# A change to a kernel

A Trainium2 kernel in Tile. Each change is traced through the code before it is run; then its result is given, and at the end why.

## The inputs

From the reference program:

~~~python
D_MODEL = 1024
BATCH = 1
SEQ = 512
DEPTH = 2
DEC_BATCH = 8
DEC_SEQ = 1
PAST_LEN = 2048
PAGE_SIZE = 128
N_A_LAYERS = DEPTH // 2
N_B_LAYERS = DEPTH - N_A_LAYERS
POOL_WINDOWS = (2, 4, 8, 16)
N_POOL_GROUPS = len(POOL_WINDOWS)
POOL_GROUP = D_MODEL // N_POOL_GROUPS
POOL_BUF = max(POOL_WINDOWS) - 1
N_HEADS = 16
N_KV = 4
HPG = N_HEADS // N_KV
HEAD_DIM = D_MODEL // N_HEADS
ROT_DIM = HEAD_DIM // 4
ROPE_THETA = 500000.0
L_CMP = 32
STRIDE = 16
CMP_PARTS = L_CMP // STRIDE
CMP_HIDDEN = 2 * HEAD_DIM
L_SEL = 64
SEL_RATIO = L_SEL // STRIDE
N_SEL = 16
WINDOW = 512
N_BRANCH = 3
D_FF = 4 * D_MODEL
NSA_QBLOCK = 32
RMS_EPS = 1e-6
NEG_INF = -1e30
FORCE_SCORE = 1e9
kernel_name = 'yoco_pool_nsa_step'
_drawn_inputs = setup_inputs
def setup_inputs(seed: int = 0) -> dict:
    key = jax.random.key(seed)
    ks = jax.random.split(key, 24)
    f32 = jnp.float32
    n_pages = PAST_LEN // PAGE_SIZE
    n_used = DEC_BATCH * n_pages
    n_pool = n_used + max(1, n_used // 4)
    win_buf = min(WINDOW, PAST_LEN)
    def nrm(k, shape, s=1.0):
        return jax.random.normal(k, shape, f32) * s
    page_table = jax.random.permutation(ks[6], n_pool)[:n_used].reshape(DEC_BATCH, n_pages).astype(jnp.int32)
    return {
        'x_prompt': nrm(ks[0], (BATCH, SEQ, D_MODEL)),
        'x_sample': nrm(ks[1], (DEC_BATCH, DEC_SEQ, D_MODEL)),
        'state_pool': nrm(ks[2], (N_A_LAYERS, DEC_BATCH, POOL_BUF, D_MODEL)),
        'cache_cmp_kv': nrm(ks[3], (n_pool, PAGE_SIZE, 2, N_KV, HEAD_DIM)),
        'cache_sel_kv': nrm(ks[4], (n_pool, PAGE_SIZE, 2, N_KV, HEAD_DIM)),
        'state_win_kv': nrm(ks[5], (DEC_BATCH, win_buf, 2, N_KV, HEAD_DIM)),
        'page_table': page_table,
        'norm_mix': 1.0 + nrm(ks[7], (DEPTH, D_MODEL), 0.05),
        'norm_ffn': 1.0 + nrm(ks[8], (DEPTH, D_MODEL), 0.05),
        'pool_w': nrm(ks[9], (N_A_LAYERS, N_POOL_GROUPS, POOL_GROUP, POOL_GROUP), POOL_GROUP ** -0.5),
        'pool_scale': 1.0 + nrm(ks[10], (N_A_LAYERS, D_MODEL), 0.1),
        'w_qg': nrm(ks[11], (N_B_LAYERS, D_MODEL, N_HEADS * HEAD_DIM + N_HEADS * N_BRANCH), D_MODEL ** -0.5),
        'w_o': nrm(ks[12], (N_B_LAYERS, N_HEADS * HEAD_DIM, D_MODEL), (N_HEADS * HEAD_DIM) ** -0.5),
        'norm_kv': 1.0 + nrm(ks[13], (D_MODEL,), 0.05),
        'w_kv': nrm(ks[14], (D_MODEL, N_BRANCH * 2 * N_KV * HEAD_DIM), D_MODEL ** -0.5),
        'cmp_pe': nrm(ks[15], (L_CMP, 2, HEAD_DIM), 0.1),
        'cmp_w1': nrm(ks[16], (2, L_CMP, HEAD_DIM, CMP_HIDDEN), (L_CMP * HEAD_DIM) ** -0.5),
        'cmp_w2': nrm(ks[17], (2, CMP_HIDDEN, HEAD_DIM), CMP_HIDDEN ** -0.5),
        'mlp_up': nrm(ks[18], (DEPTH, D_MODEL, D_FF), D_MODEL ** -0.5),
        'mlp_down': nrm(ks[19], (DEPTH, D_FF, D_MODEL), D_FF ** -0.5),
        'norm_final': 1.0 + nrm(ks[20], (D_MODEL,), 0.05),
    }
def setup_inputs(seed=0):
    import zlib
    import numpy as np
    out = dict(_drawn_inputs(seed))
    spreads = {}
    factors = {'cache_sel_kv': 3.282, 'cmp_pe': 3.359}
    for name, (base, spread) in spreads.items():
        noise = np.random.default_rng([zlib.crc32(name.encode()), seed]).standard_normal(out[name].shape)
        drawn = base * np.exp(spread * noise) if base else spread * noise
        out[name] = __import__('jax').numpy.asarray(drawn.astype(out[name].dtype))
    for name, factor in factors.items():
        out[name] = (out[name] * factor).astype(out[name].dtype)
    return out
~~~

## The kernel

This version passes the check below. Parts that the changes do not touch are left out, as marked.

~~~python
import concourse.bass as bass
import concourse.tile as tile
from concourse import mybir
from concourse.bass import ds
F32 = mybir.dt.float32
F32R = mybir.dt.float32r
BF16 = mybir.dt.bfloat16
I32 = mybir.dt.int32
AF = mybir.ActivationFunctionType
OP = mybir.AluOpType
AX = mybir.AxisListType
PSUM = bass.MemoryType.PSUM
P = 128
T = 512
DB = 8
NT = T + DB
NH = NT // 2
CT = 8
NPAGE = 16
# ... lines 20 to 23 left out
PERIOD, LATE, FIRST, SPREAD = 21.92, 87.71, 0, 0.90
BIAS = {"s0": 126.8, "s1": 1530.0, "s2": 706.1, "max0": 625.0, "max1": 112.7, "max2": -147.8, "exp0": 1016.1,
# ... lines 26 to 29 left out
        "v1EF": 190.6, "v1AB": -23.7, "v0AB": -663.7, "oh": -100.4, "ot": 429.9, "hi": 803.5, "lo": 144.1,
        "key": 1513.1, "top": 1424.0, "val": 3.2, "wt": -28.0, "soft": 213.6}
# ... lines 32 to 34 left out
KV_ORDER = (0, 1, 3, 2, 4, 5, 6, 7, 8, 9, 10, 13, 11, 12, 14, 15, 17, 19, 16, 20, 18)
# ... lines 36 to 43 left out
class Op:
    def __init__(self, eng, cost, run, after=(), bufs=(), due=1e9, lag=0.2, bias=0.0):
        self.bias = bias
        self.eng, self.cost, self.run, self.due, self.lag = eng, cost, run, due, lag
        self.after, self.bufs, self.end = [o for o in after if o], bufs, None
        for b in bufs:
            b.users.append(self)
def emit(ops, rings, taken=()):
    for o in reversed(ops):
        for p in o.after:
            p.due = min(p.due, o.due - o.cost - p.lag)
# ... lines 55 to 60 left out
    for q in queue.values():
        q.sort(key=lambda o: o.due - o.cost + o.bias)
    free = {e: 0.0 for e in queue}
    now = 0.0
    def start(o):
        t = now
        for p in o.after:
            if p.end is None:
# ... lines 69 to 71 left out
        for b in o.bufs:
            old = turns[b.kind]
            if b in old:
                continue
            x = len(old) + want.get(b.kind, 0) - rings[b.kind]
            want[b.kind] = want.get(b.kind, 0) + 1
            if x >= 0:
                for u in old[x].users:
                    if u.end is None:
# ... lines 81 to 83 left out
    while any(queue.values()):
        soon = []
        for e, q in queue.items():
# ... lines 87 to 90 left out
            for o in q:
                t = start(o)
                if t is None:
# ... lines 94 to 109 left out
class Job:
    after = None
    def __init__(self, pe=None, post=None, prep=None, loads=(), hook=None, free_prep=None, free_pe=None, bar=False):
        self.pe, self.post, self.prep, self.loads, self.hook, self.bar = pe, post, prep, loads, hook, bar
        self.free_prep, self.free_pe = free_prep or {}, free_pe or {}
def trunk(tc, a, o):
    nc = tc.nc
    a_in = a
    V, S, G, TE = nc.vector, nc.scalar, nc.gpsimd, nc.tensor
    pools = {}
    def pool(key, bufs=1, **kw):
        cm = tc.tile_pool(name=key, bufs=bufs, reuse_waits="tile", **kw)
        pools[key] = (cm, cm.__enter__())
        return pools[key][1]
    def close(*keys):
        for key in keys:
            pools.pop(key)[0].__exit__(None, None, None)
# ... lines 127 to 129 left out
    wp = pool("wp")
# ... lines 131 to 135 left out
    sums = [hd.tile([P, 16, 128], F32, name=f"sums{i}") for i in range(12)]
# ... lines 137 to 142 left out
    w2 = con.tile([P, 2, 2, 64], F32, name="w2")
# ... lines 144 to 155 left out
    def lo_of(out, x, hi):
        V.tensor_tensor(out, x, hi.bitcast(F32), op=OP.subtract)
    class W:
        def __init__(self, src, kt=8, m=128, hi=None, lo=None, home=lambda: (wp, 2)):
            self.src, self.kt, self.m, self.hi, self.lo, self.home = src, kt, m, hi, lo, home
        def load(self):
            self.raw = wp.tile([P, 8, 128], F32, name="wraw", bufs=3)
            nc.sync.dma_start(self.raw[:, 0:self.kt, 0:self.m], self.src)
        def parts(self):
            return [x[:, 0:self.kt, 0:self.m] for x in (self.raw, self.hi, self.lo)]
        def high(self):
            if self.hi is None:
                p, n = self.home()
                self.hi = p.tile([P, 8, 128], F32R, name="whi", bufs=n)
                self.lo = p.tile([P, 8, 128], F32R, name="wlo", bufs=n)
            raw, hi, _ = self.parts()
            S.activation(hi, raw, AF.Copy)
        def low(self):
            raw, hi, lo = self.parts()
            lo_of(lo, raw, hi)
        def split(self):
            self.high()
            self.low()
    def gemm(ps, w, xs, koff=0, m=128, cols=(0, 1)):
        n = len(xs)
        for k, (xh, xl) in enumerate(xs):
            for wt, x in ((w.hi, xh), (w.hi, xl), (w.lo, xh)):
                for i in cols:
                    TE.matmul(ps[0:m, i, 0:NH], wt[:, koff + k, 0:m], x[:, i * NH:(i + 1) * NH],
                              start=(k == 0 and wt is w.hi and x is xh), stop=(k == n - 1 and wt is w.lo))
    jobs = []
    room = {"w": 2, "craw": 4, "kvs": 0, "w2": 0}
    def run(js, ahead=1, done=0):
        n = len(js)
        queue = {k: [(i, f) for i, j in enumerate(js) for c, f in j.loads if c == k] for k in room}
        issued = {k: 0 for k in room}
        def pump():
            for k in room:
                q = queue[k]
                while issued[k] < len(q) and room[k] > 0:
                    q[issued[k]][1]()
                    issued[k] += 1
                    room[k] -= 1
        with_prep = [i for i, j in enumerate(js) if j.prep]
        bars = [i for i, j in enumerate(js) if j.bar]
        def preps(i):
# ... lines 202 to 209 stand in the diff
                done += 1
                for c, m in js[k].free_prep.items():
                    room[c] += m
                pump()
        late = {}
        pump()
        preps(-1)
        for i in range(n + 8):
            for f in late.pop(i, ()):
                f()
            if i >= n:
                continue
            j = js[i]
            if j.hook:
                for d in sorted(late):
                    for f in late.pop(d):
                        f()
                j.hook()
            pump()
            if j.pe:
                j.pe()
            if j.after:
                j.after()
            if j.post:
                for d, f in enumerate(j.post if isinstance(j.post, list) else [j.post]):
                    if f:
                        late.setdefault(i + 1 + d, []).insert(0, f)
            for k, m in j.free_pe.items():
                room[k] += m
            pump()
            preps(i)
    def view(ps):
        return ps[:, :, 0:NH]
    def tmp(name="tmp"):
        return st["tmp"].tile([P, NT], F32, name="tmp", bufs=2)
    st = {}
    def sq_acc(ct, rows=None):
# ... lines 247 to 249 left out
        q = tmp()
        S.activation(q, h[:, ct], AF.Square)
        V.tensor_add(accn, accn, q)
    def inv_rms(ps):
        S.preload_act_table_set(SETS)
        for i in range(2):
            sl = slice(i * NH, (i + 1) * NH)
            S.activation(rn[:, sl], ps[i][:, 0:NH], AF.Ln, bias=eps[:, 0:1])
            S.activation(rn[:, sl], rn[:, sl], AF.Exp, scale=-0.5)
    def norm_job(emit=lambda: None):
        box = {}
        def pe():
            for i in range(2):
                box[i] = st["aux"]()
                TE.matmul(box[i][:, 0:NH], onesm, accn[:, i * NH:(i + 1) * NH], start=True, stop=True)
# ... lines 265 to 267 left out
        return Job(pe=pe, post=post)
    def scaled(gi, ct):
        S.activation(xn[:, ct, 0], h[:, ct], AF.Copy, scale=gv[:, gi, ct:ct + 1])
        V.scalar_tensor_tensor(xn[:, ct, 1], h[:, ct], gv[:, gi, ct:ct + 1], xn[:, ct, 0].bitcast(F32), op0=OP.mult, op1=OP.subtract)
# ... lines 272 to 279 left out
    st["tmp"] = pa
# ... lines 281 to 291 left out
    def pe_bias(e):
        box = {}
        def pe():
            box["ps"] = pp.tile([P, 512], F32, name="aux", bufs=2)
            for p in range(2):
                for r in range(8):
                    TE.matmul(box["ps"][:, 0:1], w1u[e, p].raw[:, r], pe_sb[:, e, p, r:r + 1],
# ... lines 299 to 301 left out
        if e == 1:
            return Job(pe=pe, post=post, loads=[("craw", load_w1v)])
        return Job(pe=pe, post=post, loads=[("w", w1u[e, p].load) for p in range(2)], free_pe={"w": 2})
    def split_w1(e):
        for p in range(2):
            u = w1u[e, p]
            u.hi, u.lo = w1hi[:, 8 * p:8 * p + 8], w1lo[:, 8 * p:8 * p + 8]
            u.split()
        if e == 1:
            d = w1u[e, 0]
            V.tensor_tensor(d.raw, d.raw, w1u[e, 1].raw, op=OP.subtract)
            d.hi, d.lo = (pools["pf"][1].tile([P, 8, 128], F32R, name=f"wd{x}") for x in range(2))
            d.split()
# ... lines 315 to 318 left out
    def first_loads():
# ... lines 320 to 324 left out
        nc.sync.dma_start(w2, a["w2"])
        room["w"] += 1
    count = {"craw": 0, "chi": 0}
    def cmp_job(b, e, rq):
        box = cmpbox.setdefault((b, e), {})
        part = {}
        def load(c):
            p, bufs = (pools["pu"][1], 1) if e == 0 and b % 2 and c else (pa, 3)
            r = box["raw", c] = p.tile([P, 8, 8, 32], F32, name="craw", bufs=bufs)
            for i, pg in enumerate(pages(b * NPAGE + c * 8, 8)):
# ... lines 335 to 337 left out
        def prep():
            p = pools["pu"][1] if e == 0 and rq % 2 else pa
            hi = p.tile([P, 2, NPAGE, 32], F32R, name="chi", bufs=1)
            lo = p.tile([P, 2, NPAGE, 32], F32R, name="clo", bufs=1)
            for c in range(2):
                src = box["raw", c][:, :, 2 * rq:2 * rq + 2]
                hv = hi.rearrange("p r i s -> p i r s")[:, 8 * c:8 * c + 8]
                lv = lo.rearrange("p r i s -> p i r s")[:, 8 * c:8 * c + 8]
                S.activation(hv, src, AF.Copy)
                lo_of(lv, src, hv)
            part["hi"] = hi.rearrange("p r i s -> p r (i s)")
            part["lo"] = lo.rearrange("p r i s -> p r (i s)")
        def pe():
            if rq == 0:
                box["ps"] = pp.tile([P, 512], F32, name="hid", bufs=2)
            for r in range(2):
                for p in range(2):
                    wk = 8 * p + 2 * rq + r
                    for wt, x in ((w1hi, part["hi"]), (w1hi, part["lo"]), (w1lo, part["hi"])):
                        TE.matmul(box["ps"][:, 0:508], wt[:, wk], x[:, r, 4 * p:4 * p + 508],
                                  start=(rq == 0 and r == 0 and p == 0 and wt is w1hi and x is part["hi"]),
                                  stop=(rq == 3 and r == 1 and p == 1 and wt is w1lo))
# ... lines 360 to 364 left out
        def prep_pairs():
# ... lines 366 to 368 left out
            d = tmp()[:, 0:512].rearrange("p (r i s) -> p i r s", r=2, i=NPAGE)
            y = [pools["pf"][1].tile([P, 2, NPAGE, 16], F32R, name=n) for n in ("dhi", "dlo")]
            for c in range(2):
# ... lines 372 to 376 left out
                V.tensor_tensor(d[:, i], src[:, :, 0:4:2], src[:, :, 1:4:2], op=OP.subtract)
# ... lines 378 to 380 left out
            part["x"] = [t.rearrange("p r z i s -> p r z (i s)") for t in x]
            part["d"] = [t.rearrange("p r i s -> p r (i s)") for t in y]
        def pe_pairs():
            if rq == 0:
                box["ps"] = [pp.tile([P, 512], F32, name="hid", bufs=2) for _ in range(2)]
            (xh, xl), (dh, dl) = part["x"], part["d"]
            wd = w1u[1, 0]
            for r in range(2):
                k = 2 * rq + r
                for n, (out, wh, wl, h_, l_) in enumerate((
                        (box["ps"][0][:, 0:256], w1hi[:, k], w1lo[:, k], xh[:, r, 1], xl[:, r, 1]),
                        (box["ps"][0][:, 256:512], w1hi[:, 8 + k], w1lo[:, 8 + k], xh[:, r, 0], xl[:, r, 0]),
                        (box["ps"][1][:, 0:256], wd.hi[:, k], wd.lo[:, k], dh[:, r], dl[:, r]))):
                    for m, (wt, x) in enumerate(((wh, h_), (wh, l_), (wl, h_))):
                        TE.matmul(out, wt, x, start=(k == 0 and m == 0 and n != 1), stop=(k == 7 and m == 2),
                                  skip_group_check=True)
        def sum_pairs():
            o1, o2, m = box["ps"][0][:, 0:256], box["ps"][0][:, 256:512], box["ps"][1][:, 0:256]
            t, u = tmp(), tmp()
# ... lines 400 to 409 left out
        loads = [] if rq else [("craw", lambda: load(0)), ("craw", lambda: load(1))]
# ... lines 411 to 413 left out
        if e == 1:
            return Job(pe=pe_pairs, post=[sum_pairs, gelu_pairs] if rq == 3 else None, prep=prep_pairs, loads=loads, free_prep=frees)
        return Job(pe=pe, post=post, prep=prep, loads=loads, free_prep=frees)
    cmpbox = {}
    def cmp_finish(b, e):
        box = cmpbox[b, e]
        def pe():
            ps = pp.tile([P, 512], F32, name="aux", bufs=2)
            box["ps2"] = ps.rearrange("p (g n) -> p g n", g=4)
            for gh in range(2):
                TE.matmul(box["ps2"][64 * gh:64 * gh + 64, 0:2, 0:127], w2[:, e, 0], box["h"][:, 2 * gh:2 * gh + 2, 0:127],
                          start=True, stop=True, skip_group_check=True)
# ... lines 426 to 432 left out
        out = [Job(pe=pe, post=post)]
        if e == 1:
            def pe2():
                box["ps3"] = pp.tile([P, 512], F32, name="aux", bufs=2)
                for gl in range(2):
                    TE.transpose(box["ps3"][0:127, gl * 128:gl * 128 + 128], box["t"][:, gl, 0:127], ident)
            def post2():
                V.tensor_copy(cV[0:127, b, :], box["ps3"][0:127, 0:256])
            out.append(Job(pe=pe2, post=post2))
# ... lines 442 to 453 left out
    def take(n):
        out = []
        while n and fill:
            j = fill.pop(0)
            if isinstance(j, list):
# ... lines 459 to 465 left out
    up = pu.tile([P, CT, 16], F32, name="up")
    first_sq = []
    def first_norm():
        box = {}
        def pe():
            box["ps"] = [pp.tile([P, 512], F32, name="aux", bufs=2) for i in range(2)]
            for ct in range(CT):
                for i in range(2):
                    TE.matmul(box["ps"][i][:, 0:NH], onesm, first_sq[ct // 2][:, ct % 2, i * NH:(i + 1) * NH],
                              start=(ct == 0), stop=(ct == CT - 1))
        return Job(pe=pe, post=lambda: inv_rms(box["ps"]))
    def pool_steps(gi):
        w = 2 << gi
        c = slice(2 * gi, 2 * gi + 2)
        box = {}
        def rows(x):
            if x == 0:
                box["u"] = pu.tile([P, 2, 16 + NT], F32, name="u", bufs=2)
                V.memset(box["u"][:, :, 0:16], 0.0)
                box["s"], box["first"] = box["u"], 0
            V.scalar_tensor_tensor(box["u"][:, x, 16:], h[:, 2 * gi + x], gv[:, 0, 2 * gi + x:2 * gi + x + 1], rn, op0=OP.mult, op1=OP.mult)
        def level(lev):
            if lev == 0:
                G.tensor_copy(up[:, c], box["u"][:, :, T:T + 16])
                G.tensor_copy(us[:, c, :, 15], box["u"][:, :, 16 + T:])
                if gi == 3:
                    G.dma_start(o["pool_p"], up)
                    G.dma_start(o["pool_s"], us)
            d, s, first = 1 << lev, box["s"], box["first"]
            n = pu.tile([P, 2, 16 + T], F32, name="ws", bufs=2)
            V.tensor_add(n[:, :, first + d:], s[:, :, first + d:16 + T], s[:, :, first:16 + T - d])
            box["s"], box["first"] = n, first + d
        def means():
# ... lines 499 to 501 left out
            V.scalar_tensor_tensor(d[:, :, 0:T], s[:, :, 16:], 1.0 / w, u[:, :, 16:16 + T], op0=OP.mult, op1=OP.subtract)
            r = pu.tile([P, 2, DB], F32, name="wr", bufs=1)
            V.tensor_reduce(r, us[:, c, :, 16 - w:], axis=AX.X, op=OP.add)
            V.scalar_tensor_tensor(d[:, :, T:], r, 1.0 / w, u[:, :, 16 + T:], op0=OP.mult, op1=OP.subtract)
        return ([lambda: rows(0), lambda: rows(1)] + [lambda lev=lev: level(lev) for lev in range(gi + 1)]
                + [means, lambda: (S.activation(xn[:, c, 0], box["d"], AF.Copy), lo_of(xn[:, c, 1], box["d"], xn[:, c, 0]))])
    def mm_tile():
        return st["mm"].tile([P, 2, 512], F32, name="mm", bufs=2)
    st["mm"] = pmm
    def gemm_job(w, xs, post, koff=0, m=128, load=True, kind="w"):
        box = {}
        def pe():
            box["ps"] = mm_tile()
            gemm(box["ps"], w, xs() if callable(xs) else xs, koff, m)
        extra = dict(loads=[(kind, w.load)], prep=w.split, free_prep={kind: 1}) if load else {}
        posts = post if isinstance(post, list) else [post]
        return Job(pe=pe, post=[f and (lambda f=f: f(box["ps"])) for f in posts], **extra)
    pool_w = [W(a["pw"][i]) for i in range(2)]
    def pool_post(ct):
        def post(ps):
            V.scalar_tensor_tensor(halves(h[:, ct]), view(ps), gv[:, 6, ct:ct + 1], halves(h[:, ct]), op0=OP.mult, op1=OP.add)
        return post
    def pool_unit(ct):
        gi = ct // 2
        xs = (lambda: [(xn[:, 2 * gi + k, 0], xn[:, 2 * gi + k, 1]) for k in range(2)])
        j = gemm_job(pool_w[ct // 4], xs, pool_post(ct), koff=2 * (ct % 4), load=(ct % 4 == 0))
# ... lines 528 to 539 left out
    jobs[-1].prep = lambda: split_w1(0)
    units = iter([pool_unit(ct) for ct in range(CT)])
    steps = iter([lambda: squares((0, 1)), lambda: squares((2, 3))] + [f for gi in range(4) for f in pool_steps(gi)])
    for c in LAYER:
# ... lines 544 to 547 left out
        elif c == "u":
            jobs.append(next(units))
        else:
            p, f = jobs[-1].post, next(steps)
            if isinstance(p, list):
# ... lines 553 to 555 left out
    def open_f():
        consts()
        close("pu")
        pool("pf")
    def mlp_jobs(l, filler, done, before=lambda: None):
        ap, kind = {}, "w2" if l else "w"
# ... lines 562 to 565 left out
        at = {}
        def up_post(f):
            def post(ps):
                r = tmp()
# ... lines 570 to 576 left out
        def down_post(q, ct):
            def post(ps):
                V.tensor_add(halves(h[:, ct]), halves(h[:, ct]), view(ps))
                if q == 3:
                    done(ct)
            return post
        js, units = [], []
        for q in range(4):
            if l and q:
                js += [j for i in range(4) for j in seven_jobs(q, i, at, ap)]
            for f in range(8 if not (l and q) else 0):
                js.append(gemm_job(W(a["up"][l, 8 * q + f]), xpairs, up_post(8 * q + f), kind=kind))
                if not l and q in (1, 2):
                    js[-1].after = lambda x=("wink", "winv")[q - 1], b=f: S.dma_start(o[x][b], a_in[x][b])
                if q == f == 0:
                    js[-1].post.insert(0, None)
                    js[-1].after = lambda: (before(), open_a())
                    units.append(js[-1])
                    js.append(norm_job())
                else:
                    units.append(js[-1])
                if l and 1 <= f <= 4:
                    units[-1].post[0] = lambda x=units[-1].post[0], ct=2 * f - 2: (x(), [normed(c) for c in (ct, ct + 1)])
                js += filler()
            for ct in range(CT):
                xs = (lambda q=q: [(at[8 * q + k][:, 0], at[8 * q + k][:, 1]) for k in range(8)])
                if l and q == 3:
                    continue
                js.append(gemm_job(W(a["down"][l, q, ct]), xs, down_post(q, ct), kind=kind))
                units.append(js[-1])
                if l and not q and ct < 7:
                    js[-1].post[0] = lambda x=js[-1].post[0], ct=ct: (x(), moving(ct))
                js += filler()
        if l:
            js.append(Job(hook=open_z))
# ... lines 612 to 618 stand in the diff
    def sum_steps(n):
# ... lines 620 to 638 stand in the diff
        xs = pool("xs")
        sv["X"] = xs.tile([P, 7, 2, 4, NH], F32R, name="X")
        sv["xt"] = con.tile([P, CT, NT], F32, name="h")
        sv["n"] = 0
    def open_z():
        close("xs")
        pool("wz")
    def normed(ct):
        V.scalar_tensor_tensor(sv["xt"][:, ct], h[:, ct], gv[:, 3, ct:ct + 1], rn, op0=OP.mult, op1=OP.mult)
    def moving(i):
        x = sv["xt"].rearrange("p (k c) (h n) -> p k h c n", k=2, h=2)
        B = [[x[:, k, i] for i in range(2)] for k in range(2)]
        if i == 3:
            V.tensor_tensor(B[0][0], B[0][1], B[0][0], op=OP.subtract)
        elif i == 4:
            V.tensor_tensor(B[0][1], B[1][1], B[0][1], op=OP.subtract)
        elif i == 5:
            V.tensor_tensor(B[1][1], B[1][1], B[0][0], op=OP.subtract)
        elif i == 6:
            V.tensor_tensor(B[1][0], B[1][0], B[1][1], op=OP.subtract)
        src = (B[0][0], B[1][0], B[1][1], B[0][0], B[0][1], B[1][1], B[1][0])[i]
        S.activation(sv["X"][:, i, 0], src, AF.Copy)
        lo_of(sv["X"][:, i, 1], src, sv["X"][:, i, 0])
    def ring():
        n = sv["n"]
        sv["n"] += 1
        if n % 4 < 2:
            return [wp.tile([P, 8, 128], F32R, name=x, bufs=2) for x in ("whi", "wlo")]
        if n == 2:
            sv["dead"] = con.tile([P, 4, 2, NT], F32R, name="h").rearrange("p t z n -> p t (z n)")
        return [sv["dead"][:, 2 * (n % 4 - 2) + i, 0:1024].rearrange("p (k n) -> p k n", n=128) for i in range(2)]
    def seven_jobs(q, i, at, ap):
        f = 8 * q + 2 * i
        box = {}
        class D:
            def __init__(self, src, n=8):
                self.src, self.n = src, n
            def load(self):
                self.raw = wp.tile([P, 8, 128], F32, name="wraw", bufs=3)
                nc.sync.dma_start(self.raw[:, 0:self.n], self.src)
            def split(self):
                if self.n == 8:
                    self.hi, self.lo = ring()
                else:
                    self.hi, self.lo = (pools["xs"][1].tile([P, 4, 128], F32R, name=x) for x in ("dhi", "dlo"))
# ... lines 684 to 711 stand in the diff
        def pe4():
            times(A22, 0, 6, box["e"], first=False)
# ... lines 714 to 728 stand in the diff
            S.activation(r[:, NH:], r[:, NH:], AF.Relu)
            squares(0)
        def c21():
            r = box["r"][1]
            V.tensor_tensor(r[:, 0:NH], box["e"], box["u2"], op=OP.add)
            S.activation(r, r, AF.Relu)
            squares(1)
        def squares(x):
            r = box["r"][x]
            t = at[f + x] = ap["p"].tile([P, 2, NT], F32R, name="at", bufs=8)
            S.activation(t[:, 0], r, AF.Square)
# ... lines 740 to 752 stand in the diff
        def unit(ct, i):
            sl = slice(i * NH, (i + 1) * NH)
            box = {}
            def pe():
                box["ps"] = mm_tile()
                gemm(box["ps"], ws[ct], xs(), cols=(i,))
            def post():
                V.tensor_add(h[:, ct, sl], h[:, ct, sl], box["ps"][:, i, 0:NH])
                if ct == 0:
                    S.activation(accn[:, sl], h[:, ct, sl], AF.Square)
                    return
                sq[i] = tmp()
                S.activation(sq[i][:, sl], h[:, ct, sl], AF.Square)
                if ct < CT - 1:
                    V.tensor_add(accn[:, sl], accn[:, sl], sq[i][:, sl])
                if i and ct in ahead:
                    S.activation(h[:, ct, sl], h[:, ct, sl], AF.Copy, scale=gv[:, 5, ct:ct + 1])
            extra = {} if i else dict(loads=[("w2", ws[ct].load)], prep=ws[ct].split, free_prep={"w2": 1})
            return Job(pe=pe, post=post, **extra)
        def norm(i):
            sl = slice(i * NH, (i + 1) * NH)
            box = {}
            def pe():
                box["ps"] = st["aux"]()
                TE.matmul(box["ps"][:, 0:NH], onesm, accn[:, sl], start=True, stop=False)
                TE.matmul(box["ps"][:, 0:NH], onesm, sq[i][:, sl], start=False, stop=True)
            def post():
                S.activation(rn[:, sl], box["ps"][:, 0:NH], AF.Ln, bias=eps[:, 0:1])
                S.activation(rn[:, sl], rn[:, sl], AF.Exp, scale=-0.5)
            def rows(c):
                for ct in (c, c + 1):
                    if i and ct in ahead:
                        G.tensor_tensor(h[:, ct, sl], h[:, ct, sl], rn[:, sl], op=OP.mult)
# ... lines 786 to 788 left out
            steps = [lambda c=c: rows(c) for c in range(0, CT, 2)]
            return Job(pe=pe, post=[lambda: (post(), [f() for f in steps])] if i else [post] + steps)
        for i in range(2):
            js += [unit(ct, i) for ct in range(CT)]
        js.insert(CT + 1, norm(0))
        return js + [norm(1)]
# ... lines 795 to 798 left out
    def spill():
        G.dma_start(hsave, h)
    kb = {}
    def open_b():
        close("pf", "pa")
# ... lines 804 to 807 left out
        G.memset(kb["V2c"].bitcast(F32), 0.0)
# ... lines 809 to 811 left out
        st["tmp"] = rp
# ... lines 813 to 816 left out
        for e in range(2):
            G.memset(kb["X2"][e][:, :, :, 32].bitcast(F32), 0.0)
    SHUF = [(i + 8) % 16 if i < 16 else i for i in range(32)]
    rope_on = iter(KV_ROPE)
    def rope_parts(ps):
        out, t = st["tmp"].tile([P, NT], F32, name="kt", bufs=4), tmp()
        V.stream_shuffle(halves(t), view(ps), SHUF)
        V.tensor_tensor(halves(out), view(ps), halves(kb["rope"][:, 0]), op=OP.mult)
        (V if next(rope_on) else G).tensor_tensor(t, t, kb["rope"][:, 1], op=OP.mult)
# ... lines 826 to 833 left out
    def kv_post(br, e, gl):
        box = {}
        def keys(z, g, part):
            return kb["Kd"][64 * z:64 * z + 64, g, part, 32:].rearrange("p (k b n) -> p b k n", k=4, b=2)[:, br % 2]
        def tiles(x):
            return x.rearrange("p (k n) -> p k n", k=4)
        def evac(ps):
# ... lines 841 to 843 left out
            t = kb["vt", br, gl] = box["t"] = st["tmp"].tile([P, NT], F32, name="kt", bufs=4)
            V.tensor_tensor(halves(t), view(ps), halves(rn), op=OP.mult)
        def first(ps):
# ... lines 847 to 849 left out
            G.dma_start(o["kv"][br, e, gl], t)
            if br == 0:
                if gl == 0:
                    kb["Xf", e] = pools["ktmp"][1].tile([P, 8, 32, 4], F32, name="Xf", bufs=2)
# ... lines 854 to 856 left out
            elif e == 0:
                for s in range(2):
                    S.activation(keys(s, 2 * s + gl, 0), tiles(t[64 * s:64 * s + 64, 0:T]), AF.Copy)
                G.tensor_copy(kb["KN"][:, br - 1, gl], t[:, T:])
        def second(ps):
# ... lines 862 to 866 left out
            elif e == 0:
                for s in range(2):
                    lo_of(keys(s, 2 * s + gl, 1), tiles(t[64 * s:64 * s + 64, 0:T]), keys(s, 2 * s + gl, 0))
                    for part in range(2):
                        G.dma_start(keys(1 - s, 2 * s + gl, part), keys(s, 2 * s + gl, part))
        return [evac, first, second]
    def vt_job(br, gl):
        box = {}
        def pe():
            t = kb["vt", br, gl]
            box["ps"] = st["aux"]()
            for k in range(4):
                TE.transpose(box["ps"][:, 128 * k:128 * k + 128], t[:, 128 * k:128 * k + 128], ident)
            box["pn"] = st["aux"]("hid")
            TE.transpose(box["pn"][0:DB, 0:128], t[:, T:], ident)
# ... lines 882 to 887 left out
        return Job(pe=pe, post=post)
    def pcmp_jobs(e):
        box = {}
        ws = [W(a["w1"][e, p]) for p in range(2)]
        def part(p):
            def pe():
                if p == 0:
                    box["ps"] = pp.tile([P, 512], F32, name="hid", bufs=2)[:, 0:256].rearrange("p (c n g) -> p c n g", c=2, n=32)
                for r in range(8):
                    for wt in (ws[p].hi, ws[p].lo):
                        TE.matmul(box["ps"], wt[:, r], kb["X2"][e][:, r, :, p:p + 32],
                                  start=(p == 0 and r == 0 and wt is ws[p].hi), stop=(p == 1 and r == 7 and wt is ws[p].lo))
            def post():
                if p == 0:
                    return
                t = pools["ktmp"][1].tile([P, 32, 4], F32, name="ph", bufs=2)
                S.activation(t, box["ps"][:, 1], AF.Copy)
                V.tensor_add(t, t, box["ps"][:, 0])
                if e == 0:
                    box["h"] = pools["ktmp"][1].tile([P, 4, 32], F32, name="ph", bufs=2)
                    S.activation(box["h"], t.rearrange("p n g -> p g n"), AF.Gelu_apprx_tanh, bias=bias_pe[:, e:e + 1])
                    return
                box["h"] = pools["ktmp"][1].tile([P, 4, 4, 32], F32, name="phv", bufs=1)
                for x in range(4):
                    S.activation(box["h"][:, :, x], t.rearrange("p n g -> p g n"), AF.Gelu_apprx_tanh, bias=bias_pe[:, e:e + 1])
            return Job(pe=pe, post=post, loads=[("w", ws[p].load)], prep=ws[p].split, free_prep={"w": 1})
        def pe2():
            ps = box["ps2"] = st["aux"]()
            if e == 0:
                TE.matmul(ps[:, 0:128], w2[:, 0].rearrange("p z d -> p (z d)"), box["h"].rearrange("p g n -> p (g n)"), start=True, stop=True)
            else:
                for g in range(4):
                    TE.matmul(ps[:, 64 * g:64 * g + 64], box["h"][:, g].rearrange("p x n -> p (x n)"), w2[:, 1, 0], start=True, stop=True, skip_group_check=True)
        def post2():
            ps = box["ps2"]
            if e == 0:
                src = ps[:, 0:128].rearrange("p (g n) -> p g n", g=4)
                hi, lo = kb["Kd"][:, :, 0, 0:32], kb["Kd"][:, :, 1, 0:32]
            else:
                for i in range(2):
                    r = slice(64 * i, 64 * i + 32)
                    src = ps[r, 0:256].rearrange("p (g n) -> p g n", g=4)
                    hi, lo = kb["V2c"][r, i, :, 0:64], kb["V2c"][r, i, :, 64:128]
                    S.activation(hi, src, AF.Copy)
                    lo_of(lo, src, hi)
                return
            S.activation(hi, src, AF.Copy)
            lo_of(lo, src, hi)
        return [part(0), part(1)], Job(pe=pe2, post=post2)
# ... lines 937 to 943 left out
    def spill():
        G.dma_start(hsave, h)
# ... lines 946 to 948 left out
    jobs.append(Job(hook=open_b))
# ... lines 950 to 953 left out
    ck0.post = [ck0.post, spill]
    side = [k[0], norm_job(rope_rn), *k[1:6], ck0, k[6], ck1, k[7], cv0, cke, vt_job(1, 0), k[8], cv1, k[9], vt_job(1, 1), cve, k[10], k[11]]
    for x, d in zip(k, KV_LATER):
        x.post = delayed(x.post, d)
    js = [side[x] for x in KV_ORDER]
    [x for x in js if x in k][-1].after = lambda: [scaled(1, ct) for ct in range(CT)]
    jobs += js
    def open_q():
# ... lines 962 to 967 left out
        G.memset(kb["Qpad"], 0.0)
# ... lines 969 to 978 left out
    def q_steps(t):
        gl, j = divmod(t, 4)
        box = {}
# ... lines 982 to 991 left out
        def new():
# ... lines 993 to 998 left out
        def low(s):
            r, x = slice(64 * s, 64 * s + 64), slice(64 - 64 * s, 128 - 64 * s)
            lo_of(QOt(t)[x, s, 0:T], box["q"][r, 0:T], QOt(t)[r, s, 0:T])
        return evac, turn, high, new, low
    def q_post(t):
        evac, turn, high, new, low = q_steps(t)
# ... lines 1005 to 1010 left out
        box = {}
# ... lines 1012 to 1030 left out
        return Job(pe=pe, post=post)
    hd_of = lambda t, s: ((2 * s + t // 4) * 4 + t % 4)
    def s_jobs(t, s):
# ... lines 1034 to 1036 left out
        def job(pe_of, tiles, todo_of, off):
# ... lines 1038 to 1046 left out
                    Ps[i] = ab["P", t, s, i] = ring.tile([P, 256 * (i + 1)], F32, name=f"P{i}", bufs=1)
# ... lines 1048 to 1072 left out
            def sums():
# ... lines 1074 to 1089 left out
        def pair(x):
# ... lines 1091 to 1093 left out
        def pe01(sc, Q, K):
            X, Y = sc[:, 0], sc[:, 1]
# ... lines 1096 to 1105 left out
        def pe2(sc, Q, K):
            X, Y = sc[:, 0], sc[:, 1]
# ... lines 1108 to 1112 left out
        def pe3(sc, Q, K):
            X, Y = sc[:, 0], sc[:, 1]
# ... lines 1115 to 1126 left out
    jobs.append(Job(hook=open_q))
    jobs.append(gemm_job(W(a["wg"], m=48), xpairs, gate_post, m=48))
    def early(k):
        pe, maxima, weights, sums, scale = scores[0][k][1]
        return Job(pe=pe, post=[maxima, weights, lambda: (sums(), scale())])
    for x, d in zip(qs[:-1], Q_LATER):
        x.post = delayed(x.post, d)
    js = [vt_job(2, 0), qs[0], gate_job(), vt_job(2, 1), qs[1], early(2), qs[2], early(1), qs[3], early(0)] + qs[4:]
# ... lines 1135 to 1142 left out
    jobs.append(Job(hook=open_c))
# ... lines 1144 to 1154 left out
    def t_steps(t, s, p, kind):
        box = {}
# ... lines 1157 to 1168 left out
                pt = wp.tile([P, 1024], F32R, name="whi", bufs=2)
# ... lines 1170 to 1172 left out
        def low():
            lo_of(box["lo"], box["ps"][:, 0:n], box["hi"])
        return pe, high, low
    def pv_steps(t, s):
        g = 2 * s + t // 4
        def pe(p, kinds):
            if ab.get("pvn") != (t, s):
                ab["pv"], ab["pvn"] = ab["ps"].tile([P, 512], F32, name="pv", bufs=1), (t, s)
            first, last = kinds == "EF", kinds == "AB"
# ... lines 1182 to 1199 left out
        box = {}
# ... lines 1201 to 1207 left out
        def add():
# ... lines 1209 to 1211 left out
        def low():
            lo_of(QOt(t)[:, 1, 0:T], box["ot"], QOt(t)[:, 0, 0:T])
# ... lines 1214 to 1223 left out
        G.iota(lane, pattern=[[0, 1]], base=0, channel_multiplier=1)
# ... lines 1225 to 1249 left out
        box = {}
# ... lines 1251 to 1262 left out
    def sc_imp():
        box = {}
# ... lines 1265 to 1271 left out
        def sums():
# ... lines 1273 to 1280 left out
        def pair(out, op):
# ... lines 1282 to 1301 left out
        box = {}
# ... lines 1303 to 1311 left out
            return wp.tile([P, 2, 2, 256], F32, name="wraw", bufs=3)
        return sb["p"].tile([P, 2, 2, 256], F32, name="kvs", bufs=3)
    def fetch(box, z, q, c, cache, window):
        k = ((c * 2 + z) * 2 + q) * 4
        by_sp = 4 - q
        def load():
# ... lines 1318 to 1359 left out
        box = {}
# ... lines 1361 to 1390 left out
    def sv_cmp():
        box = {}
# ... lines 1393 to 1398 left out
        def pe2():
# ... lines 1400 to 1422 left out
    def sc_vnew():
        box = {}
# ... lines 1425 to 1430 left out
        def pe2():
# ... lines 1432 to 1436 left out
            V.tensor_tensor(t, sb["sv"].rearrange("p z (g d) -> p (z g) d", g=4),
                            sb["cs"][:, 1060:1068, None].to_broadcast([P, 8, 64]), op=OP.mult)
            os = sb["os"] = sb["p"].tile([P, 64], F32, name="sos")
            V.tensor_reduce(os, t.rearrange("p c d -> p d c"), axis=AX.X, op=OP.add)
        def pe3():
# ... lines 1442 to 1451 left out
        def low():
            for i, QO in enumerate(kb["QO"]):
                lo_of(QO[:, :, 1, T:], box["x"][:, 4 * i:4 * i + 4], QO[:, :, 0, T:])
# ... lines 1455 to 1461 left out
    def attend(wos):
        ops = []
        def op(eng, cost, run, after=(), bufs=(), **kw):
            ops.append(Op(eng, cost, run, after, bufs, **kw))
            return ops[-1]
        def last_queries():
            _, turn, high, new, low = last_q
# ... lines 1469 to 1478 left out
        taken, pbuf, before, turn = [], {}, None, {}
        for n, hd in enumerate(heads):
            t, s = hd
            due = PERIOD * (n + 1) + LATE
# ... lines 1483 to 1485 left out
            last = {}
            if n == 0:
                taken += [b for k in range(3) for b in kbuf[k]]
            for k in (2, 1, 0) if n else ():
                pe, maxima, weights, sums, scale = scores[n][k][1]
# ... lines 1491 to 1497 left out
            pe, copy, add, high, low = pv_steps(t, s)
# ... lines 1499 to 1520 left out
        line = []
        def pe_op(w, cost, run, after=(), bufs=(), **kw):
# ... lines 1523 to 1526 left out
        def loads(c, z, cache, window, box):
            out, bufs = [], []
            for q in range(2):
                load, rest = fetch(box, z, q, c, cache, window)
# ... lines 1531 to 1545 left out
        pe, post = sc_new()
        a = pe_op(0.5, 0.52, pe, [opened], bufs=[tok])
        new = op("DVE", 0.26, post, [a], [tok])
        tok = Buf("sv")
        pe, copy, steps = sc_imp()
# ... lines 1551 to 1555 left out
        pe, post = sc_mask()
# ... lines 1557 to 1580 left out
        pe, post, pe2 = sv_cmp()
# ... lines 1582 to 1584 left out
        sv = Buf("sv")
        first = pe_op(0.5, 0.97, pe2, [a] + [maxes[c] for c in range(10)], [x, sv])
# ... lines 1587 to 1595 left out
        pe, post, pe2, post2, pe3, post3, high, low = sc_vnew()
# ... lines 1597 to 1610 left out
        for n, w in enumerate(wos):
            x = op("SP", 0.6, w.load, halfs, lag=3.0, due=PERIOD * len(heads))
            if n < 2:
                hi, lo = Buf("hi"), Buf("lo")
# ... lines 1615 to 1641 left out
    jobs.append(Job(hook=open_d))
# ... lines 1643 to 1647 left out
    jobs.append(Job(hook=lambda: close("qp", "kv", "smp")))
# ... lines 1649 to 1673 left out
    out["up"] = c(tiles(i["mlp_up"]))
# ... lines 1675 to 1705 left out
        at = (288, 256, 608, 576)[q]
# ... lines 1707 to 1755 left out
~~~

## The check

Each version is built for the chip and then run in the instruction-level simulator with its race detector on. The run must end, and the outputs must be finite and agree with the reference within bounds. A version can fail by a data race, a semaphore race, a deadlock, NaN or inf, wrong values, a read of memory that it has not written, or a refusal by the build. The simulator fills memory that was never written with NaN and refuses most reads of bytes that still belong to an earlier tile. Tile gives a tile its slot at its first write; tiles of one tag take their slots in the order in which the code first writes them, while other ready work may be reordered; a deadlock over slots is found when the kernel is built.

## Change 1, to the kernel above

~~~diff
--- before.py
+++ after.py
@@ -202,8 +202,8 @@
             nonlocal done
             while bars and bars[0] <= i:
                 bars.pop(0)
-            due = ahead - sum(k > i for k in with_prep[:done])
-            for k in with_prep[done:done + due]:
+            due = getattr(js[max(i, 0)], "ahead", ahead) - sum(k > i for k in with_prep[:done])
+            for k in with_prep[done:done + max(due, 0)]:
                 if bars and k > bars[0]:
                     break
                 js[k].prep()
@@ -612,7 +612,7 @@
             js += last_quarter(xs)
         else:
             steps = [sum_steps(n) for n in range(48)]
-            for j, old, new in zip(units[4:], [()] + steps, [x[:1] for x in steps] + [()]):
+            for j, old, new in zip(units[4:], [()] * 2 + steps, [x[:1] for x in steps] + [()] * 2):
                 j.post.append(lambda fs=(*old[1:], *new[:1]): [f() for f in fs])
         js.append(Job(hook=lambda: close(*["wz"] * l, "ap")))
         return js
@@ -620,19 +620,18 @@
         pair, j = divmod(n, 4)
         box = {}
         def load():
-            box["w"] = pools["pf"][1].tile([P, 2, 2, 128], F32, name="sraw", bufs=1)
+            box["w"] = pools["pf"][1].tile([P, 2, 2, 128], F32, name="sraw", bufs=2)
             src = a["up"][1, 8 + 2 * pair:10 + 2 * pair].rearrange("f p (h j) n -> p f h j n", h=2)[:, :, :, j]
             for f in range(2):
                 G.dma_start(box["w"][:, f], src[:, f])
         def add():
-            w, x = box["w"], pools["pf"][1].tile([P, 4, 128], F32, name="sout", bufs=1)
-            box["x"] = x
-            V.tensor_tensor(x[:, 0], w[:, 1, 0], w[:, 1, 1], op=OP.add)
-            V.tensor_tensor(x[:, 1], w[:, 0, 0], w[:, 1, 0], op=OP.subtract)
-            V.tensor_tensor(x[:, 2], x[:, 0], w[:, 0, 0], op=OP.subtract)
-            V.tensor_tensor(x[:, 3], w[:, 0, 1], x[:, 2], op=OP.subtract)
+            w = box["w"]
+            V.tensor_tensor(w[:, 1, 1], w[:, 1, 0], w[:, 1, 1], op=OP.add)
+            V.tensor_tensor(w[:, 1, 0], w[:, 0, 0], w[:, 1, 0], op=OP.subtract)
+            V.tensor_tensor(w[:, 0, 0], w[:, 1, 1], w[:, 0, 0], op=OP.subtract)
+            V.tensor_tensor(w[:, 0, 1], w[:, 0, 1], w[:, 0, 0], op=OP.subtract)
         def store():
-            G.dma_start(sums[pair].rearrange("p (s j) n -> p s j n", j=4)[:, :, j], box["x"])
+            G.dma_start(sums[pair].rearrange("p (s j) n -> p s j n", j=4)[:, :, j], box["w"].rearrange("p f h n -> p (f h) n"))
         return load, add, store
     sv = {}
     def open_x():
@@ -684,28 +683,27 @@
                 S.activation(self.hi, self.raw[:, 0:self.n], AF.Copy)
                 lo_of(self.lo, self.raw[:, 0:self.n], self.hi)
         s_ = sums[4 * (q - 1) + i].rearrange("p (g k) n -> p g k n", g=2)
-        S13, A1, S24, A22 = D(s_[:, 0]), D(a["up"][1, f]), D(s_[:, 1]), D(a["up"][1, f + 1][:, 4:8], 4)
+        S24, A1, S13, A22 = D(s_[:, 0]), D(a["up"][1, f]), D(s_[:, 1]), D(a["up"][1, f + 1][:, 4:8], 4)
         def small(name):
             return pools["xs"][1].tile([P, NH], F32, name=name)
         def times(w, k0, x, out, first=True, last=True):
-            for k in range(4):
-                for wt, part in ((w.hi, 0), (w.hi, 1), (w.lo, 0)):
-                    TE.matmul(out, wt[:, k0 + k], sv["X"][:, x, part, k], start=(first and k == 0 and wt is w.hi and part == 0),
-                              stop=(last and k == 3 and wt is w.lo), skip_group_check=True)
-        def pe5():
-            t, u = mm_tile(), None
-            box["c"], box["a"] = t[:, 0, 0:NH], t[:, 1, 0:NH]
-            times(S13, 0, 3, box["c"])
+            for n, (wt, k, part) in enumerate([(w.hi, k, part) for k in range(4) for part in (0, 1)] + [(w.lo, k, 0) for k in range(4)]):
+                TE.matmul(out, wt[:, k0 + k], sv["X"][:, x, part, k], start=first and n == 0, stop=last and n == 11,
+                          skip_group_check=True)
         def pe1():
+            t = mm_tile()
+            box["a"], box["b"] = t[:, 0, 0:NH], t[:, 1, 0:NH]
             times(A1, 0, 0, box["a"])
         def pe6():
+            times(S24, 0, 5, box["b"])
+        def pe5():
             t = mm_tile()
-            box["b"], box["e"] = t[:, 0, 0:NH], t[:, 1, 0:NH]
-            times(S24, 0, 5, box["b"])
+            box["c"], box["e"] = t[:, 0, 0:NH], t[:, 1, 0:NH]
+            times(S13, 4, 3, box["c"])
+        def pe7():
+            times(S13, 0, 4, box["e"])
         def pe2():
             times(A1, 4, 1, box["a"], first=False)
-        def pe7():
-            times(S13, 4, 4, box["e"])
         def pe3():
             box["d"] = st["aux"]()[:, 0:NH]
             times(S24, 4, 2, box["d"])
@@ -714,15 +712,17 @@
         def keep1():
             box["p1"] = small("p1")
             S.activation(box["p1"], box["a"], AF.Copy)
-        def common():
-            box["u2"], box["u4"] = small("u2"), small("u4")
+        def u2():
+            box["u2"] = small("u2")
             V.tensor_tensor(box["u2"], box["b"], box["p1"], op=OP.add)
+        def u4():
+            box["u4"] = small("u4")
             V.tensor_tensor(box["u4"], box["c"], box["u2"], op=OP.add)
+        def c22():
+            box["r"] = [tmp(), tmp()]
+            V.tensor_tensor(box["r"][1][:, NH:], box["e"], box["u4"], op=OP.add)
         def c11():
-            box["r"] = [tmp(), tmp()]
             S.activation(box["r"][0][:, 0:NH], box["a"], AF.Relu)
-        def c22():
-            V.tensor_tensor(box["r"][1][:, NH:], box["e"], box["u4"], op=OP.add)
         def c12():
             r = box["r"][0]
             V.tensor_tensor(r[:, NH:], box["d"], box["u4"], op=OP.add)
@@ -740,13 +740,14 @@
             S.activation(r, r, AF.Square)
         def low(x):
             lo_of(at[f + x][:, 1], box["r"][x], at[f + x][:, 0])
-        def job(pe, w, *post):
-            return Job(pe=pe, post=list(post), **(dict(loads=[("w2", w.load)], prep=w.split, free_prep={"w2": 1}) if w else {}))
-        def nothing(j):
-            j.prep = lambda: None
+        def job(pe, w, *post, ahead=2):
+            j = Job(pe=pe, post=list(post), **(dict(loads=[("w2", w.load)], prep=w.split, free_prep={"w2": 1}) if w else {}))
+            j.ahead = ahead
             return j
-        return [job(pe5, S13), job(pe1, A1, keep1), job(pe6, S24, common), job(pe2, A22, c11), nothing(job(pe7, None, c22)),
-                job(pe3, None, c12, lambda: low(0)), job(pe4, None, *((c21, lambda: low(1)) if i < 3 else (lambda: (c21(), low(1)),)))]
+        more = 3 if i < 3 else 2
+        return [job(pe1, A1, keep1, ahead=more), job(pe6, S24, u2, ahead=more), job(pe5, S13, u4), job(pe7, None, c22),
+                job(pe2, None, c11, ahead=3), job(pe3, None, c12, lambda: low(0), ahead=3),
+                job(pe4, A22, *((c21, lambda: low(1)) if i < 3 else (lambda: (c21(), low(1)),)), ahead=more)]
     def last_quarter(xs):
         ws = [W(a["down"][1, 3, ct], **({} if ct < 2 else dict(home=lambda: (pools["wz"][1], CT - 2)))) for ct in range(CT)]
         js, sq, ahead = [], {}, (3, 5)
~~~

### Trace

1. The diff, hunk by hunk.
 - `preps`: the look-ahead becomes `getattr(js[max(i, 0)], "ahead", ahead)`, and the slice uses `max(due, 0)`.
 - `mlp_jobs`, layer 0: `[()] * 2` moves add and store one unit later than before.
 - `sum_steps`: `sraw` gets two slots, `sout` goes, the sums are made in place, and the stored order changes.
 - `seven_jobs` matmuls: `sums` halves renamed, terms of `times` reordered, PSUM pairs become (a, b) and (c, e), jobs reordered.
 - Posts: `common` splits into `u2` and `u4`; `c22` now runs before `c11` and allocates both `tmp` tiles.
 - Jobs: `nothing` goes, each job gets `ahead`, and A22 moves to the `pe4` job.

2. Look-ahead arithmetic. Before, a fixed `ahead` kept `due` at zero or more. Now a job with 3 can be followed by one with the default; should that give a negative `due`, `max(due, 0)` yields an empty slice. With i = -1 the lookup is `js[0]`. Any `ahead` of at least 1 preps the next job in time, because preps go in order. Each `js[k].prep()` is followed by `room[c] += m` and `pump()`, so loads stay ahead in the same order, and the raw tile exists when a split reads it.

3. Sum pipeline. `zip` has 50 entries: 48 steps plus two. Layer 0 has 4 × 16 = 64 units, so `units[4:]` holds 60. Unit 4 issues load 0, unit 5 load 1, unit 6 add 0, store 0, load 2. Unit 30 does add 24, store 24, load 26. Unit 53 does add 47, store 47.
 - Could load n overwrite a slot not yet stored? Load n takes the slot of n-2, and its own lambda runs store n-2 first. Could lambdas of neighbouring units swap in `late`? In the old code a swap would have run `add` before `box["w"]` existed, so they run in unit order. The slot wait points at work already emitted.
 - Space: 2 × 2 KiB of `sraw` replaces 2 KiB plus 2 KiB. Equal.

4. In-place sums, with w00 = A11, w01 = A12, w10 = A21, w11 = A22.
 - w11 becomes A21 + A22 = S1, while w10 is still original.
 - w10 becomes A11 - A21 = S3, while w00 is still original.
 - w00 becomes S1 - A11 = S2; w01 becomes A12 - S2 = S4.
 Each output overlays exactly one of its inputs at the same addresses and step. The Trainium skill warns that the DVE's drain does not make a same-engine read-after-write safe; Tile adds those waits itself. `"p f h n -> p (f h) n"` merges contiguous dims and gives S2, S4, S3, S1.

5. Does the reader match? `"p (g k) n"` with g = 2: g0 holds S2 at k 0–3 and S4 at 4–7; g1 holds S3 and S1. The new code has `S24` = g0 and `S13` = g1. `times(S24, 0, 5, b)` is S2·X5, `times(S24, 4, 2, d)` S4·X2, `times(S13, 4, 3, c)` S1·X3, `times(S13, 0, 4, e)` S3·X4. The old order S1, S3, S2, S4 with old offsets gave the same four products. Agreement.

6. `times` lists eight hi terms (k by part) and four lo terms: 12, with n running 0 to 11. Start falls on n = 0 and stop on n = 11. The old three terms for each k are all there.

7. PSUM. `mm_tile` is [P, 2, 512] fp32, so each half is one 2 KiB bank. Tile 1 has a in bank 0 and b in bank 1; tile 2 has c and e. Could another start clear bits under a or e before `pe2` or `pe4` accumulates? The Trainium skill's PSUM page says a `first_mm` clears only the bank holding its output; a and e are alone in theirs. `keep1` reads a after J0 and before `pe2` in J4; `c22` reads e after `pe7` and before `pe4`. With two slots, tile 1' is written in the next J0, after `c11` (J5) and `u2` (J2). Tile 2' is written in the next J2, after `c21`, which runs at the next J0's start. Closed.

8. Posts: J1 keep1, J2 u2, J3 u4, J4 c22, J5 c11, J6 c12, next J0 c21. u2 needs b and p1; u4 needs c and u2; c22 needs e and u4: all produced earlier. The single `u2` slot is rewritten at the next J2, after `c21`; `u4` at the next J3, after `c12`. For `tmp`, `c22` writes r[1] first and `c11` r[0] next. The previous pair is last read by `low(0)` at J0 and `low(1)` at J1, before J4. r[0] gets both halves from c11 and c12, and r[1] from c22 and c21, before the squares.

9. The ring under deeper look-ahead. Preps sit at J0 (A1), J1 (S24), J2 (S13), J6 (A22); ring numbers in unit u are 3u, 3u+1, 3u+2. With ahead 3, 3, 2, 2, 3, 3, 3 the next unit's A1 is prepped after J1, S24 after J4, S13 after J6, and its A22 after its own J0.
 - Is ring n written before the last read of n-4? u = 1: ring 4 (S24) replaces ring 0 (A1), last read by `pe2` in J4; prepped after J4. Ring 5 replaces S24 of u0, last read in J5; prepped after J6.
 - u = 2: ring 6 replaces u0's S13, long read; ring 7 replaces u1's A1, read in J4; ring 8 replaces u1's S24, read in J5.
 - u = 3: rings 9, 10, 11 repeat this pattern.
 For the manual halves of `dead` this order decides values; it holds everywhere. `dhi`/`dlo` are rewritten after J0 or J1, past the previous J6.

10. `dead` takes the tag `h` when n = 2, which `xt` uses. Could the prep at n = 2 precede `moving(6)`? `moving(6)` runs in the post of ct 6, at the start of ct 7's iteration. Ring 2 is the third seven-job; the two `whi` slots limit the default to 2, so n = 2 comes only after J0. Even a prep after ct 7 would be late enough.

11. End of a quarter, i = 3, `more` = 2. After J1, A22; after J2, the next W, which takes slot 0 of `whi`, last held by ring 8; after J4, one more W in slot 1, last held by ring 9 (A1, read in J4). After J6 no more. In quarter 3 these are `ws[0]` and `ws[1]`, homed in `wp`. Could `ws[2]` ask for `wz` before `open_z`? J4 and J5 with 3 already hold J6, ws[0], ws[1]; J6 with 2 holds two. No. `close("xs")` follows c21 and both lows, which run before the hook.

12. The riskiest new access is the split of S24' into A1's ring place; it is closed by `ahead=3` first appearing on the `pe2` job, after whose matmuls the prep is emitted. The products, banks and slots agree, and no printed line leaves a fault. Hidden lines cover only unchanged code. Forecast: it passes.

Verdict before the run: it passes the check (chance of passing: 90 in 100).

### Result

The version passed the check.

## Why change 1 passed

A near version deadlocked:

~~~text
DeadlockException: Deadlock detected!
Tile whi_14147 (needed by I-14149, InstActivation from kernel.py::683) is waiting for a slot of tag 'whi' (without tag= or offset=, a tile's tag is its name) of pool 'wp' (bufs=2); all of that tag's slots are held by whi_14024, whi_14083.
Tile wraw_14151 (needed by I-14152, InstDMACopy from kernel.py::677) is waiting for a slot of tag 'wraw' (without tag= or offset=, a tile's tag is its name) of pool 'wp' (bufs=3); all of that tag's slots are held by wraw_14106, wraw_14112, wraw_14130.
If the tiles on a line above must be live at the same time, raise bufs= for their tag or give some of them another tag.
[cut]
~~~

From that version to this one:

~~~diff
--- before.py
+++ after.py
@@ -741,11 +741,12 @@
         def low(x):
             lo_of(at[f + x][:, 1], box["r"][x], at[f + x][:, 0])
-        def job(pe, w, *post, ahead=3 if i < 3 else 2):
+        def job(pe, w, *post, ahead=2):
             j = Job(pe=pe, post=list(post), **(dict(loads=[("w2", w.load)], prep=w.split, free_prep={"w2": 1}) if w else {}))
             j.ahead = ahead
             return j
-        return [job(pe1, A1, keep1), job(pe6, S24, u2), job(pe5, S13, u4), job(pe7, None, c22), job(pe2, None, c11),
-                job(pe3, None, c12, lambda: low(0)),
-                job(pe4, A22, *((c21, lambda: low(1)) if i < 3 else (lambda: (c21(), low(1)),)))]
+        more = 3 if i < 3 else 2
+        return [job(pe1, A1, keep1, ahead=more), job(pe6, S24, u2, ahead=more), job(pe5, S13, u4), job(pe7, None, c22),
+                job(pe2, None, c11, ahead=3), job(pe3, None, c12, lambda: low(0), ahead=3),
+                job(pe4, A22, *((c21, lambda: low(1)) if i < 3 else (lambda: (c21(), low(1)),)), ahead=more)]
     def last_quarter(xs):
         ws = [W(a["down"][1, 3, ct], **({} if ct < 2 else dict(home=lambda: (pools["wz"][1], CT - 2)))) for ct in range(CT)]
~~~

The tightest place is when each split takes a ring place. In one unit the places go to A1, S24 and S13 in turn. The fourth place after A1's therefore goes to the next unit's S24, while A1 is read until `times(A1, 4, 1, box["a"], first=False)` in `pe2`.

The version keeps `ahead=2` on the `pe5` and `pe7` jobs. After either, only A22 and the next A1 may be prepared. The next S24 is split after the `pe2` job, whose `ahead=3` admits A22, A1 and S24.

The near version gave every job 3 for `i < 3`. After `pe5` it counted A22, the next A1 and the next S24, so that split was emitted two jobs before A1's last read. For the first unit this is place 4, a `whi` tile reusing place 0. The message fits: a `whi` tile at an InstActivation, both slots held, and an InstDMACopy queued for `wraw`. The held tiles are likely the first unit's A1 and S24. The message is cut and does not print the whole cycle of waits.

The deciding rule comes from the code: `ring()` gives `whi` two slots and reuses a place four `ring()` calls later (A22's split takes none). The message confirms the exhausted slots.

On a chip. No chip run of this version is shown, and a pass in the simulator leaves that open.

The trace in hindsight. Step 9 decided it: its sequence 3, 3, 2, 2, 3, 3, 3 places the next S24 after J4, and recounting confirms that. Step 12 misstates the line: "`ahead=3` first appearing on the `pe2` job". For `i < 3`, `more` is 3, so the `pe1` and `pe6` jobs carry 3 already; what delays the split is the default 2 on `pe5` and `pe7`. Step 10 rests on a guess, "the two `whi` slots limit the default to 2", since the call of `run` is left out. The pass settles, for the simulator, the doubts on the in-place sums, the banks and `wz`.

To carry over. When look-ahead for tile splits is deepened, list for every job which split it now admits, and check that the split is emitted after the last read of the tile whose slot or manual place it reuses.
